# A change to a kernel

A Trainium2 kernel in raw Bass. Each change is traced through the code before it is run; then its result is given, and at the end why.

## The inputs

From the reference program:

~~~python
D_MODEL = 2048
BATCH = 1
SEQ = 256
DEPTH = 1
MEM_LEN = 256
ROPE_THETA = 500000.0
EPS = 1e-6
Q_BLOCK = 128
NEG = -1e30
NSA_HEADS = 16
NSA_KV_HEADS = 4
NSA_HPG = NSA_HEADS // NSA_KV_HEADS
NSA_DK = 96
NSA_DV = 64
NSA_ROT = NSA_DK // 4
CMP_BLOCK = 32
CMP_STRIDE = 16
SEL_BLOCK = 64
SEL_TOPK = 16
WINDOW = 512
MLA_HEADS = 16
MLA_NOPE = 64
MLA_ROPE = 32
MLA_DV = 64
MLA_Q_RANK = 512
MLA_KV_RANK = 256
XA_HEADS = 4
XA_DIM = 128
D_FF = 4 * D_MODEL
SPLITS = (NSA_HEADS * NSA_DK,
          NSA_KV_HEADS * NSA_DK, NSA_KV_HEADS * NSA_DV,
          NSA_KV_HEADS * NSA_DK, NSA_KV_HEADS * NSA_DV,
          NSA_KV_HEADS * NSA_DK, NSA_KV_HEADS * NSA_DV,
          NSA_HEADS * 3,
          MLA_Q_RANK, MLA_KV_RANK, MLA_ROPE,
          D_MODEL, D_MODEL)
D_IN = (NSA_HEADS * NSA_DK + 3 * NSA_KV_HEADS * (NSA_DK + NSA_DV) + NSA_HEADS * 3
        + MLA_Q_RANK + MLA_KV_RANK + MLA_ROPE + 2 * D_MODEL)
PLE_DIM = 256
HEAD_DIM = 128
ATTN_HEADS = 8
def setup_inputs(seed=0):
    out = dict(first_inputs(seed))
    for name, value in second_inputs(seed + 1).items():
        if name != "x":
            out[name + "_2"] = value
    return out
def setup_inputs(seed=0):
    import zlib
    import numpy as np
    out = dict(_drawn_inputs(seed))
    spreads = {}
    factors = {'g_mix': 7.244,
     'cmp_pos_k': 8.0,
     'cmp_pos_v': 8.0,
     'mla_g_q': 8.0,
     'mla_g_kv': 8.0,
     'g_xattn': 8.0,
     'g_mem': 8.0,
     'g_mlp': 2.667,
     'q_norm_2': 8.0,
     'k_norm_2': 8.0,
     'g_ret_2': 3.051,
     'g_ple_2': 22.522,
     'b_ple_gate_2': 200.0}
    for name, (base, spread) in spreads.items():
        noise = np.random.default_rng([zlib.crc32(name.encode()), seed]).standard_normal(out[name].shape)
        drawn = base * np.exp(spread * noise) if base else spread * noise
        out[name] = __import__('jax').numpy.asarray(drawn.astype(out[name].dtype))
    for name, factor in factors.items():
        out[name] = (out[name] * factor).astype(out[name].dtype)
    return out
~~~

## The kernel

This version passes the check below. Parts that the changes do not touch are left out, as marked.

~~~python
from contextlib import ExitStack
import numpy as np
import concourse.bass as bass
from concourse import mybir
F32 = mybir.dt.float32
F32R = mybir.dt.float32r
BF16 = mybir.dt.bfloat16
ALU = mybir.AluOpType
ACT = mybir.ActivationFunctionType
AX = mybir.AxisListType
ds = bass.ds
P = 128
SEQ = 256
TT = SEQ // P
D = 2048
KT = D // P
COLS = 512
GKT = 4
GSIZE = GKT * COLS
RAW = 4
SPLIT = 2
EPS = 1e-6
NEG = -1e30
HEADS, KVH, DK, DV = 16, 4, 96, 64
HPG = HEADS // KVH
# ... lines 26 to 32 left out
O_GN = O_VW + KVH * DV
O_CQ = O_GN + 3 * HEADS
QR, KVR, ROPE = 512, 256, 32
O_CKV = O_CQ + QR
O_KR = O_CKV + KVR
QKV = O_KR + ROPE
O_GA, O_GB = QKV, QKV + D
ROTA = DK // 4
NOPE = 64
CB, CS = 32, 16
NC = (SEQ - CB) // CS + 1
# ... lines 44 to 88 left out
    for name, (at, n) in CONST.items():
        one[:, at:at + n] = np.asarray(parts[name], f32).reshape(P, n)
    two = np.zeros((P, NCONST2), f32)
# ... lines 92 to 94 left out
    for tq, tk in ((0, 0), (1, 0), (1, 1)):
# ... lines 96 to 101 left out
    for name, (at, n) in CONST2.items():
# ... lines 103 to 108 left out
    def val(self, name, off=0, div=1, mul=1):
        v = (self.n[name] + off) // div * mul
        if self.i is None:
            return v
        assert self.step[name] % div == 0
        return self.i * (self.step[name] // div * mul) + v
# ... lines 115 to 131 left out
def plan_items():
    items = []
    def add(kind, **what):
        n = sum(x["kind"] == kind for x in items)
        p = sum(x["kind"] in ("attn", "ret") for x in items)
        u = sum(x["kind"] in ("attn", "ret", "cmp") for x in items)
        items.append(dict(kind=kind, n=n, p=p, u=u, **what))
        return n
# ... lines 140 to 143 left out
        kind, g = groups[i]
        return [("q", kind, g, i % 2), ("k", kind, g, i % 2)]
    for what, kind, g, slot in preps(0):
        last = add("prep", what=what, fam=kind, g=g, slot=slot)
    for i, (kind, g) in enumerate(groups):
        nxt, need = preps(i + 1), last + 1
        if nxt:
# ... lines 151 to 161 stand in the diff
                last = add("prep", what=what, fam=k2, g=g2, slot=s2)
    first = len(items)
    for what in "kq":
        last = add("prep", what=what, fam="xa", g=0, slot=0)
    for pair in (0, 1):
# ... lines 167 to 169 left out
    for what, kind, g, slot in preps(0):
        last = add("prep", what=what, fam=kind, g=g, slot=slot)
    for i, (kind, g) in enumerate(groups):
        nxt, need = preps(i + 1), last + 1
        if i == 0:
            what, k2, g2, s2 = nxt.pop(0)
            last = add("prep", what=what, fam=k2, g=g2, slot=s2)
        for pair in (0, 1):
            add("ret" if kind == "ret" else "attn", fam=kind, g=g, slot=i % 2, pair=pair, br=0, need=need)
            if nxt:
                what, k2, g2, s2 = nxt.pop(0)
                last = add("prep", what=what, fam=k2, g=g2, slot=s2)
    return items, (range(0, first), range(first, second), range(second, len(items)))
# ... lines 183 to 188 stand in the diff
    total = 471
    ctx = ExitStack()
    with ctx:
        base = -(-nc.sbuf_base // 64) * 64
        KB = 1024
# ... lines 194 to 199 left out
        A_AT, B_AT, H_AT, W_AT = 64 * KB, 96 * KB, 128 * KB, 144 * KB
# ... lines 201 to 205 left out
        qkv = sb("qkv", [P, TT, QKV], F32, W_AT)
# ... lines 207 to 211 left out
        chi = sb("chi", [P, 6, SEQ], F32R, H_AT)
        clo = sb("clo", [P, 6, SEQ], F32R, H_AT + 6 * KB)
        qT = sb("qT", [P, 2, 4 * SEQ], F32, H_AT)
        kT = sb("kT", [P, 2, 4 * SEQ], F32, H_AT + 8 * KB)
        kcat = sb("kcat", [P, TT, HEADS, DK], F32, B_AT)
        vm = sb("vm", [P, TT, HEADS * DV], F32, B_AT + 12 * KB)
# ... lines 218 to 256 left out
        pr = sb("pr", [P, TT, D], F32, W_AT + 16 * KB)
# ... lines 258 to 267 left out
        identb = sc("identb", [P], BF16)
        maskb = sc("maskb", [P], BF16)
        gT = sc("gT", [P])
        gT2 = sc("gT2", [14])
# ... lines 272 to 274 left out
        rstd = sc("rstd", [11, TT])
        gsig = sc("gsig", [TT, HEADS, 3])
        kccT = sc("kccT", [NB4], parts=DK)
# ... lines 278 to 280 left out
        csum = sc("csum", [4, 8])
# ... lines 282 to 284 left out
        pc_s = nc.alloc_sbuf_tensor_at("pc_s", [P, TT, HPG, NC], F32, offset=base + B_AT + 21 * KB)
        pc = nc.alloc_sbuf_tensor_at("pc", [P, TT, HPG, 32], F32, offset=base + B_AT + 22 * KB)
# ... lines 287 to 293 left out
        def const(name):
            at, n = CONST[name]
            return con[:, at:at + n]
# ... lines 297 to 300 left out
        acc = [ctx.enter_context(nc.psum_tensor(f"acc{s}", [P, 2 * COLS], F32)) for s in range(2)]
        tb = [ctx.enter_context(nc.psum_tensor(f"tb{s}", [P, 2 * COLS], F32)) for s in range(2)]
        def sem(name):
            return ctx.enter_context(nc.semaphore(name))
# ... lines 305 to 313 left out
        raw_in = [sem(f"raw_in{s}") for s in range(RAW)]
        w_hi, w_lo, mm_done = sem("w_hi"), sem("w_lo"), sem("mm_done")
        acc_free = [sem(f"acc_free{s}") for s in range(2)]
        turn_ready, turn_hi, turned = sem("turn_ready"), sem("turn_hi"), sem("turned")
        small_ready = sem("small_ready")
        ssq_done, var_ready, rstd_ready = sem("ssq_done"), sem("var_ready"), sem("rstd_ready")
        h_ready = sem("h_ready")
        hid_ready = sem("hid_ready")
        a_link, v_link = sem("a_link"), sem("v_link")
        cmp_t, cmp_pos, cmp_h, cmp_in, cmp_th, cmp_g, cmp_o, cmp_end = map(sem, (
            "cmp_t", "cmp_pos", "cmp_h", "cmp_in", "cmp_th", "cmp_g", "cmp_o", "cmp_end"))
        mla_ready, gsig_ready = sem("mla_ready"), sem("gsig_ready")
        front, prep_done, exp_done = sem("front"), sem("prep_done"), sem("exp_done")
        cmp_mask, cmp_sub, cmp_exp = sem("cmp_mask"), sem("cmp_sub"), sem("cmp_exp")
        cmp_p, cmp_pt, cmp_pts, cmp_pv, cmp_done = map(sem, (
            "cmp_p", "cmp_pt", "cmp_pts", "cmp_pv", "cmp_done"))
        max_done, pt_done, pv_done, o_done = map(sem, ("max_done", "pt_done", "pv_done", "o_done"))
        pts_done, ptv_done = sem("pts_done"), sem("ptv_done")
        qk_var, qk_rstd, qk_ready, r_var, r_rstd, r_ready = map(sem, (
# ... lines 333 to 338 stand in the diff
        tok = lambda ap: ap.rearrange("(t p) n -> p t n", p=P)
        block = ctx.enter_context(nc.Block())
# ... lines 341 to 357 left out
        G_FILL, FILL_KT, FILL_COLS = 45, 8, 256
        FILL_UNITS = 2 * KT
# ... lines 360 to 376 stand in the diff
            at, seen = {}, 0
            for m in sorted(FILL):
                for _ in range(FILL[m]):
                    seen += 1
                    if seen % FILL_KT == 0:
# ... lines 382 to 387 stand in the diff
        R_Z = 10
        NSSQ = {R_X: 4, R_CQ: 1, R_CKV: 1, R_MEM: 4}
# ... lines 390 to 393 left out
        def col(n):
            return slice(n * COLS, (n + 1) * COLS)
# ... lines 396 to 398 left out
        def v2(ap):
            return ap.rearrange("p (t n) -> p t n", t=2)
        @block.sync
        def _(sp):
# ... lines 403 to 528 left out
        def _(pe):
            w = Walk()
            def turn(srcs, wait=None, into=None):
                if wait:
                    wait()
                if w.n["turn"] >= 2:
                    pe.wait_ge(turned, w.val("turn", -1))
                for n, src in enumerate(srcs):
                    last = nc.tensor.transpose((into or tb[w.n["turn"] % 2])[:, n * P:(n + 1) * P], src, ident)
                last.then_inc(turn_ready, 1)
                w.n["turn"] += 1
            def pieces(src, c0, n=GKT):
                return [src[:, t, c0 + k * P:c0 + (k + 1) * P] for k in range(n) for t in range(TT)]
            def products(c, n0, cols, hi, lo, kts, slot, goff, gcols, first, last):
                for k, kt in enumerate(kts):
                    for t in range(TT):
                        o = acc[c % 2][:, t * COLS:t * COLS + cols]
                        tt = slice(t * P, (t + 1) * P)
                        wc = slice(k * gcols + goff, k * gcols + goff + cols)
                        st, sp_ = first and k == 0, last and k == len(kts) - 1
                        nc.tensor.matmul(o, hi[:, kt, tt], whi[:, slot, wc], start=st, stop=False)
                        nc.tensor.matmul(o, hi[:, kt, tt], wlo[:, slot, wc], start=False, stop=False)
                        mm = nc.tensor.matmul(o, lo[:, kt, tt], whi[:, slot, wc], start=False, stop=sp_)
                return mm
# ... lines 553 to 556 left out
            def chunk(hi, lo, kts=KT, kt0=0, cols=COLS, hook=None, need=()):
# ... lines 558 to 561 left out
                for j in range(groups):
                    if j in hooks:
                        hooks[j]()
                    if j in need:
                        pe.wait_ge(turned, w.val("turn", -need[j] if isinstance(need, dict) else 0))
                    pe.wait_ge(w_lo, w.val("group", 1))
                    products(w.n["chunk"], 0, cols, hi, lo, [kt0 + j * gk + k for k in range(gk)],
                             w.n["group"] % SPLIT, 0, cols, j == 0, j == groups - 1).then_inc(mm_done, 1)
                    w.n["group"] += 1
                w.n["chunk"] += 1
            AHEAD = {0: 2, 1: 1, 2: 1, 3: 0}
            def two_chunks(hi, lo, kt0, need=True):
                if need:
                    pe.wait_ge(turned, w.val("turn"))
# ... lines 576 to 585 stand in the diff
            def busy(n):
                for _ in range(n):
                    nc.tensor.matmul(tb[1][:, COLS:2 * COLS], junk[:, 0:P], junk[:, :], start=True, stop=True)
# ... lines 589 to 592 left out
            nc.tensor.transpose(tb[1][:, 0:KT], grows[0:KT, :], ident[0:KT, 0:KT]).then_inc(setup, 1)
# ... lines 594 to 708 left out
            def fill(n):
                for u in range(filled[0], filled[0] + n):
# ... lines 711 to 727 left out
                    if k == FILL_KT - 1:
                        last.then_inc(mm_done, 1)
                        w.n["group"] += 1
                filled[0] += n
            def attend(call, ready):
                ms = list(calls[call])
                pe.wait_ge(turned, w.val("turn"))
                c = w.n["chunk"]
                def front_of(m):
# ... lines 737 to 742 left out
                    if it["kind"] == "prep":
                        key = (it["fam"], it["what"])
                        if key in ready:
                            pe.wait_ge(*ready.pop(key))
                        d = DHEAD[it["fam"]]
# ... lines 748 to 763 stand in the diff
                        d = DHEAD[f]
# ... lines 765 to 773 stand in the diff
                                last = nc.tensor.matmul(o[:, SEQ:CAUSAL], k[:, P:SEQ], q[:, P:SEQ],
                                                        start=True, stop=True)
                            elif f == "xa":
                                for t in range(TT):
                                    last = nc.tensor.matmul(o[:, t * SEQ:(t + 1) * SEQ], q[:, t * P:(t + 1) * P],
# ... lines 779 to 788 stand in the diff
                    it = items[m]
                    if it["kind"] == "attn":
# ... lines 791 to 795 left out
                        pr_ = bufs(it["fam"])[2]
# ... lines 797 to 801 left out
                    elif it["kind"] == "cmp":
                        pe.wait_ge(cmp_p, it["n"] + 1)
# ... lines 804 to 807 left out
                def end_of(m):
# ... lines 809 to 822 left out
                    else:
# ... lines 824 to 829 left out
                        for n in range(2):
                            hd = 4 * it["g"] + 2 * it["pair"] + n
                            for t in range(TT):
                                bs = [b for b, (tq, _) in enumerate(BLOCKS[f]) if tq == t]
# ... lines 834 to 839 left out
                for m in range(ms[0], ms[-1] + 3):
                    if m <= ms[-1]:
# ... lines 842 to 856 stand in the diff
                        taken_by(pe, c)
                    if extra:
# ... lines 859 to 964 left out
        NORMS = (R_X, R_CQ, R_CKV, R_MEM, R_XA, R_MLP, R_FIN, R_MIX2, R_FFN2, R_PLE)
# ... lines 966 to 968 left out
        def _(act):
            w = Walk()
            def conv(n):
                for _ in range(n):
                    g = w.n["group"]
                    if w.i is None and g >= total:
                        return
                    act.wait_ge(raw_in[g % RAW], w.val("group", 0, RAW, 16) + 16)
                    if g >= SPLIT:
                        act.wait_ge(mm_done, w.val("group", 1 - SPLIT))
                    n_ = elements(g) if w.i is None else GSIZE
                    nc.scalar.activation(whi[:, g % SPLIT, 0:n_], raw[:, g % RAW, 0:n_], ACT.Copy).then_inc(w_hi, 1)
                    w.n["group"] += 1
            def block_of(n, hook=None, ev=None, early=False):
                def out():
                    act.wait_ge(mm_done, w.val("used", n))
                    ev()
                hooks = hook if isinstance(hook, dict) else {n // 2: hook} if hook else {}
                for j in range(n + 1):
                    if j in hooks:
                        hooks[j]()
                    if early and j == n - 1:
                        out()
                    if j < n:
                        conv(1)
                if ev and not early:
                    out()
                w.n["used"] += n
                w.n["chunk"] += 1
            def take(dst, func=ACT.Copy, r=None, cols=COLS, src=lambda s: s, by=None):
                if r == R_Z:
                    act.wait_ge(z_rstd, 1)
                elif r is not None:
                    act.wait_ge(rstd_ready, NORMS.index(r) + 1)
                c = w.n["chunk"]
                for t in range(TT):
                    scale = 1.0 if r is None else rstd[:, r, t:t + 1]
                    last = nc.scalar.activation(dst(t), src(acc[c % 2][:, t * COLS:t * COLS + cols]), func, scale=scale)
                last.then_inc(by or acc_free[c % 2], 1)
            def turn(hi, kt0, n=GKT, g=None, src=None):
                act.wait_ge(turn_ready, w.val("turn", 1))
                src = src or tb[w.n["turn"] % 2]
                if g is None:
                    last = nc.scalar.activation(hi[:, kt0:kt0 + n, :].rearrange("p k n -> p (k n)"),
                                                src[:, 0:n * SEQ], ACT.Copy)
                else:
                    for k in range(n):
                        last = nc.scalar.activation(hi[:, kt0 + k, :], src[:, k * SEQ:(k + 1) * SEQ], ACT.Copy,
                                                    scale=g[:, k:k + 1])
                last.then_inc(turn_hi, 1)
                w.n["turn"] += 1
# ... lines 1020 to 1061 left out
            for c in range(2):
                conv(1)
                act.wait_ge(mm_done, 7 + c)
# ... lines 1065 to 1071 left out
            def gelu(s):
                d = (DK, DV)[s]
                act.wait_ge(cmp_h, s + 1)
                nc.scalar.activation(hid[0:d, s, 3, 0:NB4], tb[s][0:d, 0:NB4], ACT.Gelu_apprx_tanh).then_inc(cmp_g, 1)
            def latent_squares(o, n, r, c):
                taken_by(act, c - 1)
                taken_by(act, c)
                for t in range(TT):
                    square(qkv[:, t, o:o + n], r, t, 0)
            act.wait_ge(small_ready, 5)
# ... lines 1082 to 1090 stand in the diff
            for n in range(3):
                block_of(1, ev=lambda: take(lambda t: qm[:, t, col(n)], r=R_CQ))
            for t in range(TT):
# ... lines 1094 to 1109 stand in the diff
                    last = nc.scalar.activation(gb0[:, t, half * FILL_COLS:(half + 1) * FILL_COLS],
                                                tb[1][:, COLS + t * FILL_COLS:COLS + (t + 1) * FILL_COLS],
                                                ACT.Copy, scale=rstd[:, R_X, t:t + 1])
# ... lines 1113 to 1121 stand in the diff
                        between[m]()
                    if call == 0:
                        fill_step(m)
                    if m - 1 in calls[call] and items[m - 1]["kind"] == "attn":
                        f, p = items[m - 1]["fam"], items[m - 1]["p"]
                        pt = {"xa": probTx, "nsa": probT, "mla": probT}.get(f, probT2)
                        act.wait_ge(pt_done, items[m - 1]["n"] + 1)
                        nc.scalar.activation(pt[:, p % 2, 0, :], tb[0][:, 0:len(BLOCKS[f]) * P],
                                             ACT.Copy).then_inc(pts_done, 1)
# ... lines 1131 to 1135 left out
                    if it["kind"] == "prep":
                        q_, k_ = {"xa": (qTx, kTx), "nsa": (qT, kT), "mla": (qT, kT)}.get(f, (qT2, kT2))
# ... lines 1138 to 1145 stand in the diff
                        nc.scalar.activation(pc_s[:, :, :, :], pc_s[:, :, :, :], ACT.Exp).then_inc(cmp_exp, 1)
                    elif it["kind"] == "attn":
                        act.wait_ge(max_done, it["n"] + 1)
                        pr_ = {"xa": probx, "nsa": prob, "mla": prob}.get(f, prob2)
                        p = it["p"]
                        for n in range(2):
# ... lines 1152 to 1159 stand in the diff
            attend(0)
            def gates(i, last=False):
# ... lines 1162 to 1255 left out
                        turn(ahi, 12, 2)
                    block_of(pairs, (lambda: ple_turn(n - 1)) if last else None)
# ... lines 1258 to 1265 stand in the diff
                    for m, (t, c) in enumerate(LAST):
                        c = slice(c.start - 3 * COLS, c.stop - 3 * COLS)
# ... lines 1268 to 1273 left out
        def _(dve):
            w = Walk()
            V = nc.vector
            def link(ins):
                ins.then_inc(v_link, 1)
                w.n["link"] += 1
            def linked():
                dve.wait_ge(v_link, w.val("link"))
            def conv(n):
                for _ in range(n):
                    g = w.n["group"]
                    if w.i is None and g >= total:
                        return
                    dve.wait_ge(w_hi, w.val("group", 1))
                    n_ = elements(g) if w.i is None else GSIZE
                    V.tensor_tensor(wlo[:, g % SPLIT, 0:n_], raw[:, g % RAW, 0:n_],
                                    whi[:, g % SPLIT, 0:n_].bitcast(F32), ALU.subtract).then_inc(w_lo, 1)
                    w.n["group"] += 1
            def block_of(n, hook=None, ev=None, early=False):
                def out():
                    dve.wait_ge(mm_done, w.val("used", n))
                    c = w.n["chunk"]
                    ev(acc[c % 2], acc_free[c % 2])
                hooks = hook if isinstance(hook, dict) else {n // 2: hook} if hook else {}
                for j in range(n + 1):
                    if j in hooks:
                        hooks[j]()
                    if early and j == n - 1:
                        out()
                    if j < n:
                        conv(1)
                if ev and not early:
                    out()
                w.n["used"] += n
                w.n["chunk"] += 1
            def turn(hi, lo, kt0, n=GKT, g=None, src=None):
                dve.wait_ge(turn_hi, w.val("turn", 1))
                src = src or tb[w.n["turn"] % 2]
                if g is None:
                    flat = lambda x: x[:, kt0:kt0 + n, :].rearrange("p k n -> p (k n)")
                    last = V.tensor_tensor(flat(lo), src[:, 0:n * SEQ], flat(hi).bitcast(F32), ALU.subtract)
                else:
                    for k in range(n):
                        last = V.scalar_tensor_tensor(lo[:, kt0 + k, :], src[:, k * SEQ:(k + 1) * SEQ],
                                                      g[:, k:k + 1], hi[:, kt0 + k, :].bitcast(F32),
                                                      ALU.mult, ALU.subtract)
                last.then_inc(turned, 1)
                w.n["turn"] += 1
            def variance(r, size):
                dve.wait_ge(ssq_done, squares_before_end(r))
                n = NSSQ.get(r, 4)
                if n > 1:
                    link(V.tensor_reduce(var[:, r, :], ssq[:, r, :, 0:n], AX.X, ALU.add))
                    linked()
                    src = var[:, r, :]
                else:
                    src = ssq[:, r, :, 0]
                link(V.tensor_scalar(var[:, r, :], src, 1.0 / size, EPS, ALU.mult, ALU.add))
                linked()
                V.reciprocal(var[:, r, :], var[:, r, :]).then_inc(var_ready, 1)
# ... lines 1334 to 1410 left out
            def cmp_out():
# ... lines 1412 to 1418 left out
                last.then_inc(cmp_end, 1)
# ... lines 1420 to 1427 left out
            bh = ROPE // 2
            kr = qkv[:, :, O_KR:QKV]
# ... lines 1430 to 1444 stand in the diff
                    for c in (C_UQ + 1, C_UQ + 2):
                        taken_by(dve, c)
# ... lines 1447 to 1450 left out
                dve.wait_ge(mm_done, 37)
                V.tensor_copy(kcat[:, :, :, NOPE:DK], kr.unsqueeze(2).to_broadcast([P, TT, HEADS, ROPE])
                              ).then_inc(mla_ready, 1)
# ... lines 1454 to 1464 left out
            def front_of(m):
                it = items[m]
# ... lines 1467 to 1496 stand in the diff
                if it["kind"] == "attn":
                    pt = {"xa": probTx, "nsa": probT, "mla": probT}.get(f, probT2)
# ... lines 1499 to 1505 stand in the diff
                    V.tensor_tensor(probT2[:, p % 2, :, :], v2(acc[bank(m)][:, :])[:, :, 0:CAUSAL], dec, ALU.mult
                                    ).then_inc(ptv_done, 1)
# ... lines 1508 to 1511 left out
            def end_of(m):
                it = items[m]
                if it["kind"] == "cmp":
                    dve.wait_ge(cmp_p, it["n"] + 1)
# ... lines 1516 to 1523 left out
                        dve.wait_ge(gsig_ready, 1)
                    link(V.tensor_tensor(csum[:, 3, :].rearrange("p (t h) -> p t h", t=TT),
# ... lines 1526 to 1541 stand in the diff
                    at = 0 if m in calls[0] else u % 2 * COLS
                    dve.wait_ge(pv_done, u + 1)
                    src = tb[1][:, at:at + 4 * dv].rearrange("p (n t d) -> p n t d", n=2, t=TT)
                    if f == "ret":
                        V.tensor_copy(o_view(it), src).then_inc(o_done, 1)
                        return
                    linked()
                    if u:
                        dve.wait_ge(o_done, u)
# ... lines 1551 to 1553 left out
                    if f == "nsa":
                        hd = 4 * it["g"] + 2 * it["pair"]
                        link(V.tensor_tensor(rinv[:, 1, :].rearrange("p (n t) -> p n t", t=TT), r,
                                             gsig[:, :, hd:hd + 2, it["br"]].rearrange("p t h -> p h t"), ALU.mult))
# ... lines 1558 to 1564 stand in the diff
                    else:
                        V.tensor_tensor(o_view(it), src, k, ALU.mult).then_inc(o_done, 1)
            def head_sums_of(m):
                it = items[m]
                at = 4 * it["g"] + 2 * it["pair"]
                dve.wait_ge(o_done, it["u"] + 1)
# ... lines 1571 to 1576 left out
            def attend(call, between={}):
                ms = calls[call]
                for m in range(ms[0], ms[-1] + 3):
                    if m in between:
                        between[m]()
                    if m <= ms[-1]:
                        front_of(m)
                    steps = [(end_of, m - 2), (middle_of, m - 1)]
                    if m - 1 in ms and items[m - 1]["kind"] == "ret":
                        steps.reverse()
# ... lines 1587 to 1597 stand in the diff
                block_of(4)
                mixed_turn = lambda n: (lambda: turn(mhi, mlo, 4 * n)) if last else None
                block_of(2, mixed_turn(0), ev=lambda s, done: (
                    dve.wait_ge(acc_free[(w.n["chunk"] - 1) % 2], w.val("chunk", -1, 2) + 1),
                    V.tensor_tensor(out_(), v2(s[:, :]), sga[:, :, :], ALU.mult).then_inc(done, 1)))
                block_of(4, mixed_turn(1))
                def second(s, done):
                    c = w.n["chunk"]
                    dve.wait_ge(acc_free[(c - 1) % 2], w.val("chunk", -1, 2) + 1)
                    dve.wait_ge(acc_free[c % 2], w.val("chunk", -2, 2) + 1)
                    link(V.tensor_tensor(sgb[:, :, :], v2(s[:, :]), sgb[:, :, :], ALU.mult))
                    linked()
                    V.tensor_tensor(out_(), out_(), sgb[:, :, :], ALU.add).then_inc(done, 1)
# ... lines 1611 to 1763 left out
            def gud(pairs=4, first=False, last=False):
                for n in range(pairs):
                    def gate(s, done):
                        dve.wait_ge(gate_sig, w.val("gate", 1))
                        for t in range(TT):
                            ins = V.scalar_tensor_tensor(gsl[:, t, :], s[:, t * COLS:(t + 1) * COLS],
# ... lines 1770 to 1772 left out
                    def up(s, done):
                        dve.wait_ge(acc_free[(w.n["chunk"] - 1) % 2], w.val("chunk", -1, 2) + 1)
                        for t in range(TT):
                            ins = V.scalar_tensor_tensor(hid1[n % 2][:, t, :], s[:, t * COLS:(t + 1) * COLS],
                                                         rstd[:, R_FFN2, t:t + 1], gsl[:, t, :], ALU.mult, ALU.mult)
                        ins.then_inc(done, 1)
# ... lines 1779 to 1787 left out
                    block_of(pairs, (lambda: ple_turn(n - 1)) if last else None, add_h(n), early=last)
            w.n["gate"] = 2
# ... lines 1790 to 1799 stand in the diff
                link(V.tensor_tensor(gu[n % 2][:, :, :], gu[n % 2][:, :, :], pr[:, :, col(n)], ALU.mult))
                linked()
                V.tensor_tensor(h[:, :, col(n)], h[:, :, col(n)], gu[n % 2][:, :, :], ALU.add).then_inc(out_ready, 1)
            for n in range(3):
                def logits(s, done):
                    if n == 0:
                        dve.wait_ge(rstd_ready, len(NORMS))
# ... lines 1807 to 1858 left out
~~~

## The check

Each version is built for the chip and then run in the instruction-level simulator with its race detector on. The run must end, and the outputs must be finite and agree with the reference within bounds. A version can fail by a data race, a semaphore race, a deadlock, NaN or inf, wrong values, a read of memory that it has not written, or a refusal by the build. The simulator fills memory that was never written with NaN and refuses most reads of bytes that still belong to an earlier tile. The race detector takes semaphore waits and drains, with what follows from them, as order. Queue order serves between TensorE's matmuls and transposes, except in the row-tile case below; on another engine it does not order a compute instruction's write after an earlier compute instruction's read, whatever the distance. It also counts as data races, when nothing orders them, two engines on one PSUM bank and 32-partition quadrant, reads included; two matmuls from different row tiles of one tiling mode into one bank and quadrant; and two Pool instructions in which different Q7 cores both read or both write the same 16 partitions, the cores being counted from each operand's start partition. A wait on an engine's compute instruction covers its earlier compute instructions. Most reads of SBUF or PSUM bytes last written under another tensor's name are refused, padding included.

## Change 1, to the kernel above

~~~diff
--- before.py
+++ after.py
@@ -151,11 +151,12 @@
             what, k2, g2, s2 = nxt.pop(0)
             last = add("prep", what=what, fam=k2, g=g2, slot=s2)
         if kind == "nsa":
-            add("cmp", g=g, slot=i % 2, need=need)
             todo = [(pair, br) for br in (1, 2) for pair in (0, 1)]
         else:
             todo = [(pair, 0) for pair in (0, 1)]
         for j, (pair, br) in enumerate(todo):
+            if kind == "nsa" and j == 2:
+                add("cmp", g=g, slot=i % 2)
             add("attn", fam=kind, g=g, slot=i % 2, pair=pair, br=br, need=need)
             if nxt and j == 0:
                 what, k2, g2, s2 = nxt.pop(0)
@@ -183,6 +184,12 @@
 DHEAD = {"nsa": DK, "mla": NOPE + ROPE, "xa": XD, "moba": D2, "ret": D2}
 VHEAD = {"nsa": DV, "mla": DV, "xa": XD, "moba": D2, "ret": D2}
 BLOCKS = {f: ((0, 0), (1, 0), (1, 1)) for f in ("nsa", "mla", "moba", "ret")}
+KC_AT, KS_AT, KW_AT = 1, 16, 16 + SEQ
+def score_cols(it, t):
+    if it["fam"] == "nsa" and it["br"] == 1:
+        return ((16, 16 + P), (32 + P, 32 + 3 * P))[t]
+    bs = [b for b, (tq, _) in enumerate(BLOCKS[it["fam"]]) if tq == t]
+    return bs[0] * P, (bs[-1] + 1) * P
 BLOCKS["xa"] = ((0, 0), (0, 1), (1, 0), (1, 1))
 def build(nc, a, out):
     items, calls = plan_items()
@@ -333,6 +340,7 @@
             "qk_var", "qk_rstd", "qk_ready", "r_var", "r_rstd", "r_ready"))
         gate_sig, out_ready, z_rstd = sem("gate_sig"), sem("out_ready"), sem("z_rstd")
         fill_free, gate_b0 = sem("fill_free"), sem("gate_b0")
+        mm_half = sem("mm_half")
         def ktiles(w):
             return w.rearrange("(kt p) n -> p kt n", p=P)
         win, win2 = ktiles(a["w_in"]), ktiles(a["w_in_2"])
@@ -360,17 +368,8 @@
         ga0 = qkv[:, :, O_CQ:O_CQ + COLS]
         gb0 = qkv[:, :, O_KC:O_KC + COLS]
         def fill_plan():
-            plan = {m: 1 for m in range(3)}
-            for m in calls[0]:
-                if items[m]["kind"] == "cmp":
-                    plan.update({m: 1, m + 1: 1, m + 3: 1})
-                elif items[m].get("fam") == "mla" and items[m]["kind"] == "attn":
-                    plan[m] = 1
-            late = [m for m in range(calls[0][-1] - 14, calls[0][-1] + 1) if m not in plan]
-            for m in late:
-                if sum(plan.values()) < FILL_UNITS - 2:
-                    plan[m] = 1
-            plan[calls[0][-1] + 1] = FILL_UNITS - 2 - sum(plan.values())
+            plan = {m: 1 for m in calls[0] if m < 2 or items[m]["kind"] != "prep"}
+            assert sum(plan.values()) == FILL_UNITS - 2
             return plan
         FILL = fill_plan()
         def fill_ends():
@@ -382,6 +381,8 @@
                         at[m] = seen // FILL_KT
             return at
         FILL_ENDS = fill_ends()
+        def fronts(m):
+            return sum(it["kind"] != "cmp" for it in items[:m + 1])
         def taken_by(eng, c):
             eng.wait_ge(acc_free[c % 2], c // 2 + 1)
         R_X, R_CQ, R_CKV, R_XA, R_MEM, R_MLP, R_FIN, R_MIX2, R_FFN2, R_PLE = range(10)
@@ -576,10 +577,9 @@
                 pe.wait_ge(w_lo, w.val("group", 1))
                 for half in range(2):
                     fresh()
-                    mm = products(w.n["chunk"], 0, COLS, hi, lo, [kt0, kt0 + 1], w.n["group"] % SPLIT,
-                                  half * COLS, 2 * COLS, True, True)
+                    products(w.n["chunk"], 0, COLS, hi, lo, [kt0, kt0 + 1], w.n["group"] % SPLIT,
+                             half * COLS, 2 * COLS, True, True).then_inc(mm_done if half else mm_half, 1)
                     w.n["chunk"] += 1
-                mm.then_inc(mm_done, 1)
                 w.n["group"] += 1
             def x_turn(n):
                 turn(pieces(h, n * COLS), lambda: pe.wait_ge(x_in[n], 16))
@@ -748,16 +748,7 @@
                         for n, src in enumerate(src_of(it)):
                             last = nc.tensor.transpose(s[0:d, n * P:(n + 1) * P], src, ident)
                     elif it["kind"] == "cmp":
-                        if "cmp" in ready:
-                            pe.wait_ge(*ready.pop("cmp"))
-                        pe.wait_ge(prep_done, it["need"])
-                        g = it["g"]
-                        for t in range(TT):
-                            for n in range(HPG):
-                                last = nc.tensor.matmul(
-                                    s[:, (t * HPG + n) * 16:(t * HPG + n) * 16 + NC],
-                                    qT[0:DK, it["slot"], n * SEQ + t * P:n * SEQ + (t + 1) * P],
-                                    kccT[:, g * NC:(g + 1) * NC], start=True, stop=True)
+                        return
                     else:
                         pe.wait_ge(prep_done, it["need"])
                         f = it["fam"]
@@ -765,9 +756,9 @@
                         q_, k_ = bufs(f)[:2]
                         for n in range(2):
                             hl = 2 * it["pair"] + n
-                            kl = it["br"] - 1 if f == "nsa" else hl
+                            k0 = (KS_AT, KW_AT)[it["br"] - 1] if f == "nsa" else hl * SEQ
                             q = q_[0:d, it["slot"], hl * SEQ:(hl + 1) * SEQ]
-                            k = k_[0:d, it["slot"], kl * SEQ:(kl + 1) * SEQ]
+                            k = k_[0:d, it["slot"], k0:k0 + SEQ]
                             o = s[:, n * COLS:(n + 1) * COLS]
                             if it["kind"] == "ret":
                                 nc.tensor.matmul(o[:, 0:SEQ], k[:, 0:P], q, start=True, stop=True)
@@ -779,10 +770,14 @@
                                                             k, start=True, stop=True)
                             else:
                                 for t in range(TT):
-                                    at, nk = t * P, (t + 1) * P
-                                    nc.tensor.matmul(o[:, at:at + nk], q[:, t * P:(t + 1) * P], k[:, 0:nk],
+                                    at, end = score_cols(it, t)
+                                    nk = end - at
+                                    if it["br"] == 1:
+                                        at, nk = at - NC, nk + NC
+                                        k = k_[0:d, it["slot"], KC_AT:KS_AT + SEQ]
+                                    nc.tensor.matmul(o[:, at:end], q[:, t * P:(t + 1) * P], k[:, 0:nk],
                                                      start=True, stop=False)
-                                    last = nc.tensor.matmul(o[:, at + nk - P:at + nk], identb[:, :], maskb[:, :],
+                                    last = nc.tensor.matmul(o[:, end - P:end], identb[:, :], maskb[:, :],
                                                             start=False, stop=True)
                     last.then_inc(front, 1)
                 def middle_of(m):
@@ -842,15 +837,15 @@
                         front_of(m)
                     if ms[0] <= m - 2:
                         end_of(m - 2)
+                    if ms[0] <= m - 1 <= ms[-1]:
+                        middle_of(m - 1)
                     if call == 0:
                         fill(FILL.get(m, 0))
-                    if ms[0] <= m - 1 <= ms[-1]:
-                        middle_of(m - 1)
                 for m in ms[-2:]:
                     pe.wait_ge(*released(m))
             def attended(call):
                 pe.wait_ge(o_done, items[calls[call][-1]]["u"] + 1)
-            attend(0, {("nsa", "q"): (cmp_in, 2), "cmp": (cmp_end, 1), ("mla", "q"): (mla_ready, 1)})
+            attend(0, {("nsa", "q"): (cmp_in, 2), ("mla", "q"): (mla_ready, 1)})
             def turn_chunk(src, n, c=None, extra=None):
                 def wait():
                     if c is not None:
@@ -1082,9 +1077,8 @@
             block_of(4, ev=lambda: take(lambda t: qkv[:, t, col(6)], r=R_X))
             block_of(4, {3: lambda: (gelu(0), gelu(1))}, lambda: take(lambda t: qkv[:, t, col(7)], r=R_X))
             last = QKV - 8 * COLS
-            block_of(4, {2: lambda: latent_squares(O_CQ, QR, R_CQ, 7)},
-                     ev=lambda: take(lambda t: qkv[:, t, 8 * COLS:QKV], r=R_X, cols=last))
-            block_of(4, {1: lambda: turn(chi, 0, 4, gT2[:, 0:4]),
+            block_of(4, ev=lambda: take(lambda t: qkv[:, t, 8 * COLS:QKV], r=R_X, cols=last))
+            block_of(4, {1: lambda: (turn(chi, 0, 4, gT2[:, 0:4]), latent_squares(O_CQ, QR, R_CQ, 7)),
                          2: lambda: (turn(chi, 4, 2, gT2[:, 4:6]), latent_squares(O_CKV, KVR, R_CKV, 8)),
                          3: lambda: (root(R_CQ), root(R_CKV))},
                      ev=lambda: take(lambda t: ga0[:, t, :], ACT.Sigmoid, R_X))
@@ -1094,16 +1088,14 @@
                 last = nc.scalar.activation(gsig[:, t, :, :].rearrange("p h b -> p (h b)"),
                                             qkv[:, t, O_GN:O_GN + 3 * HEADS], ACT.Sigmoid)
             last.then_inc(gsig_ready, 1)
-            def two(dst, r=None, src=lambda s: s):
-                act.wait_ge(mm_done, w.val("used", 1))
-                for half in range(2):
-                    take(lambda t: dst(t, half), r=r, src=src)
-                    w.n["chunk"] += 1
+            def two(n, dst, r=None, src=lambda s: s):
+                act.wait_ge(mm_half, n)
+                take(dst, r=r, src=src)
+                w.n["chunk"] += 2
                 conv(1)
                 w.n["used"] += 1
-            two(lambda t, half: kcat[:, t, 8 * half:8 * half + 8, 0:NOPE], R_CKV,
-                lambda s: s.rearrange("p (h d) -> p h d", d=NOPE))
-            two(lambda t, half: vm[:, t, col(half)], R_CKV)
+            two(1, lambda t: kcat[:, t, 0:8, 0:NOPE], R_CKV, lambda s: s.rearrange("p (h d) -> p h d", d=NOPE))
+            two(2, lambda t: vm[:, t, col(0)], R_CKV)
             def fill_out(half):
                 act.wait_ge(mm_done, G_FILL + 2 * half + 2)
                 for t in range(TT):
@@ -1113,9 +1105,9 @@
                 last.then_inc(fill_free, 1)
             def fill_step(m):
                 if m - 1 in FILL_ENDS:
-                    conv(1)
                     if FILL_ENDS[m - 1] == 2:
                         fill_out(0)
+                    conv(1)
             def attend(call, between={}):
                 for m in [*calls[call], calls[call][-1] + 1]:
                     if m in between:
@@ -1138,8 +1130,15 @@
                         n = 2 * SEQ if (f, it["what"]) == ("nsa", "k") else 4 * SEQ
                         d = DHEAD[f]
                         scale = d ** -0.5 if it["what"] == "q" and f != "ret" else 1.0
-                        act.wait_ge(front, m + 1)
-                        nc.scalar.activation((q_ if it["what"] == "q" else k_)[0:d, it["slot"], 0:n],
+                        k0 = 0
+                        if (f, it["what"]) == ("nsa", "k"):
+                            k0 = KS_AT
+                            if it["g"] == 0:
+                                act.wait_ge(cmp_end, 1)
+                            nc.scalar.activation(kT[0:d, it["slot"], KC_AT:KS_AT],
+                                                 kccT[:, it["g"] * NC:(it["g"] + 1) * NC], ACT.Copy)
+                        act.wait_ge(front, fronts(m))
+                        nc.scalar.activation((q_ if it["what"] == "q" else k_)[0:d, it["slot"], k0:k0 + n],
                                              s[0:d, 0:n], ACT.Copy, scale=scale).then_inc(prep_done, 1)
                     elif it["kind"] == "cmp":
                         act.wait_ge(cmp_sub, it["n"] + 1)
@@ -1152,8 +1151,9 @@
                             for t in range(TT):
                                 bs = [b for b, (tq, _) in enumerate(BLOCKS[f]) if tq == t]
                                 at, end = bs[0] * P, (bs[-1] + 1) * P
+                                c0, c1 = score_cols(it, t)
                                 last = nc.scalar.activation(
-                                    pr_[:, p % 2, n, at:end], s[:, n * COLS + at:n * COLS + end], ACT.Exp,
+                                    pr_[:, p % 2, n, at:end], s[:, n * COLS + c0:n * COLS + c1], ACT.Exp,
                                     bias=negmax[:, p % 2, n * TT + t:n * TT + t + 1],
                                     accum_out=sums[:, p % 4, n * TT + t:n * TT + t + 1])
                         last.then_inc(exp_done, 1)
@@ -1258,8 +1258,8 @@
             gud(first=True)
             gud()
             gud(3, last=True)
-            two(lambda t, half: pr[:, t, col(half)])
-            two(lambda t, half: pr[:, t, col(2 + half)])
+            two(3, lambda t: pr[:, t, col(0)])
+            two(4, lambda t: pr[:, t, col(2)])
             for n in range(4):
                 block_of(4, (lambda: (ple_turn(3), root(R_PLE))) if n == 0 else None)
                 if n == 3:
@@ -1430,15 +1430,26 @@
             def kr_rope():
                 taken_by(dve, 8)
                 rope(kr[:, :, 0:bh], kr[:, :, bh:ROPE], cs["cosb"], cs["sinb"], scratch(rtmp, TT, bh))
-            block_of(4, {1: cmp_out, 2: lambda: variance(R_CQ, QR)})
-            block_of(4, {1: lambda: turn(chi, clo, 0, 4, gT2[:, 0:4]), 2: lambda: turn(chi, clo, 4, 2, gT2[:, 4:6]),
+            block_of(4, {1: cmp_out})
+            block_of(4, {1: lambda: turn(chi, clo, 0, 4, gT2[:, 0:4]),
+                         2: lambda: (turn(chi, clo, 4, 2, gT2[:, 4:6]), variance(R_CQ, QR)),
                          3: lambda: (variance(R_CKV, KVR), kr_rope())})
             for _ in range(3):
                 block_of(1)
-            for _ in range(2):
+            def second_half(dst, r=None, src=lambda s: s):
+                dve.wait_ge(mm_done, w.val("used", 1))
+                c = w.n["chunk"] + 1
+                if r is not None:
+                    dve.wait_ge(rstd_ready, NORMS.index(r) + 1)
+                for t in range(TT):
+                    o, s = dst(t), src(acc[c % 2][:, t * COLS:(t + 1) * COLS])
+                    ins = V.tensor_copy(o, s) if r is None else V.tensor_scalar(o, s, rstd[:, r, t:t + 1], None, ALU.mult)
+                ins.then_inc(acc_free[c % 2], 1)
                 conv(1)
                 w.n["used"] += 1
                 w.n["chunk"] += 2
+            second_half(lambda t: kcat[:, t, 8:16, 0:NOPE], R_CKV, lambda s: s.rearrange("p (h d) -> p h d", d=NOPE))
+            second_half(lambda t: vm[:, t, col(1)], R_CKV)
             def mla_operands(t):
                 qr = qm[:, :, :].rearrange("p t (h d) -> p t h d", d=DK)
                 if t < TT:
@@ -1467,30 +1478,34 @@
                 s = acc[bank(m)]
                 if it["kind"] == "attn":
                     p, f = it["p"], it["fam"]
-                    dve.wait_ge(front, m + 1)
+                    dve.wait_ge(front, fronts(m))
+                    b4 = const("cadd").rearrange("p (t c) -> p t c", t=TT).unsqueeze(1).to_broadcast([P, 2, TT, NC])
                     for t in range(TT):
-                        bs = [b for b, (tq, _) in enumerate(BLOCKS[f]) if tq == t]
-                        src = v2(s[:, :])[:, :, bs[0] * P:(bs[-1] + 1) * P]
+                        src = v2(s[:, :])[:, :, slice(*score_cols(it, t))]
+                        if t and f == "nsa" and it["br"] == 1:
+                            linked()
+                            mine = slice(2 * it["pair"], 2 * it["pair"] + 2)
+                            link(V.tensor_tensor(
+                                pc_s[:, :, mine, :].rearrange("p t h c -> p h t c"),
+                                v2(s[:, :])[:, :, 0:2 * (16 + P)].rearrange("p h (t c) -> p h t c", t=TT)[:, :, :, KC_AT:KS_AT],
+                                b4, ALU.add))
                         last = V.tensor_reduce(
                             negmax[:, p % 2, :].rearrange("p (n t) -> p n t", t=TT)[:, :, t], src,
                             AX.X, ALU.max, negate=True)
                     last.then_inc(max_done, 1)
                 elif it["kind"] == "cmp":
-                    dve.wait_ge(front, m + 1)
-                    sc_ = s[:, 0:TT * HPG * 16].rearrange("p (t h c) -> p t h c", t=TT, h=HPG)[:, :, :, 0:NC]
-                    b4 = lambda n: const(n).rearrange("p (t c) -> p t c", t=TT).unsqueeze(2
-                        ).to_broadcast([P, TT, HPG, NC])
                     fl = lambda x: x.rearrange("p t h c -> p (t h) c")
                     wide = lambda x: x.unsqueeze(2).to_broadcast([P, TT * HPG, NC])
                     linked()
-                    V.tensor_tensor(pc_s[:, :, :, :], sc_, b4("cadd"), ALU.add).then_inc(cmp_mask, 1)
-                    dve.wait_ge(cmp_mask, it["n"] + 1)
                     link(V.tensor_reduce(csum[:, 0, :], fl(pc_s[:, :, :, :]), AX.X, ALU.max))
                     linked()
                     V.tensor_tensor(fl(pc_s[:, :, :, :]), fl(pc_s[:, :, :, :]), wide(csum[:, 0, :]), ALU.subtract
                                     ).then_inc(cmp_sub, 1)
-                    dve.wait_ge(cmp_exp, it["n"] + 1)
-                    V.tensor_tensor(pc[:, :, :, 0:NC], pc_s[:, :, :, :], b4("cmul"), ALU.mult).then_inc(cmp_p, 1)
+            def probs_of(m):
+                it = items[m]
+                b4 = const("cmul").rearrange("p (t c) -> p t c", t=TT).unsqueeze(2).to_broadcast([P, TT, HPG, NC])
+                dve.wait_ge(cmp_exp, it["n"] + 1)
+                V.tensor_tensor(pc[:, :, :, 0:NC], pc_s[:, :, :, :], b4, ALU.mult).then_inc(cmp_p, 1)
             def middle_of(m):
                 it = items[m]
                 f, p, u = it.get("fam"), it["p"], it["u"]
@@ -1499,7 +1514,7 @@
                     dve.wait_ge(pt_done, it["n"] + 1)
                     V.tensor_copy(pt[:, p % 2, 1, :], tb[0][:, COLS:COLS + len(BLOCKS[f]) * P]).then_inc(ptv_done, 1)
                 elif it["kind"] == "ret":
-                    dve.wait_ge(front, m + 1)
+                    dve.wait_ge(front, fronts(m))
                     dve.wait_ge(pv_done, u - 1)
                     hd = 4 * it["g"] + 2 * it["pair"]
                     dec = const2("decay").rearrange("p (h n) -> p h n", h=H2)[:, hd:hd + 2, :]
@@ -1526,16 +1541,15 @@
                                          csum[:, 2, :].rearrange("p (t h) -> p t h", t=TT),
                                          gsig[:, :, HPG * it["g"]:HPG * (it["g"] + 1), 0], ALU.mult))
                     dve.wait_ge(pv_done, it["u"] + 1)
-                    at = 0
+                    dve.wait_ge(o_done, it["u"])
                     linked()
                     g = it["g"]
-                    for t in range(TT):
-                        o = qkv[:, t, g * HPG * DV:(g + 1) * HPG * DV].rearrange("p (h d) -> p h d", d=DV)
-                        src = tb[1][:, at + t * HPG * DV:at + (t + 1) * HPG * DV].rearrange(
-                            "p (h d) -> p h d", d=DV)
-                        k = csum[:, 3, t * HPG:(t + 1) * HPG].unsqueeze(2).to_broadcast([P, HPG, DV])
-                        ins = V.tensor_tensor(o, src, k, ALU.mult)
-                    ins.then_inc(o_done, 1)
+                    o = qkv[:, :, g * HPG * DV:(g + 1) * HPG * DV]
+                    src = tb[1][:, 0:TT * HPG * DV]
+                    each = src.rearrange("p (h d) -> p h d", d=DV)
+                    link(V.tensor_tensor(each, each, csum[:, 3, :].unsqueeze(2).to_broadcast([P, TT * HPG, DV]), ALU.mult))
+                    linked()
+                    V.tensor_tensor(o, o, v2(src), ALU.add).then_inc(o_done, 1)
                 elif it["kind"] in ("attn", "ret"):
                     f, u = it["fam"], it["u"]
                     dv = VHEAD[f]
@@ -1558,7 +1572,7 @@
                         linked()
                         r = rinv[:, 1, :].rearrange("p (n t) -> p n t", t=TT)
                     k = r.unsqueeze(3).to_broadcast([P, 2, TT, dv])
-                    if f == "nsa":
+                    if f == "nsa" and it["br"] == 2:
                         link(V.tensor_tensor(o_tmp[:, :, :, :], src, k, ALU.mult))
                         linked()
                         V.tensor_tensor(o_view(it), o_view(it), o_tmp[:, :, :, :], ALU.add).then_inc(o_done, 1)
@@ -1587,11 +1601,13 @@
                     for step, k in steps:
                         if k in ms:
                             step(k)
+                    if m in ms and items[m]["kind"] == "cmp":
+                        probs_of(m)
                     if m - 2 in ms and items[m - 2]["kind"] == "ret":
                         head_sums_of(m - 2)
                     if call == 0 and m - 1 in FILL_ENDS:
                         conv(1)
-            at = next(m for m in calls[0] if items[m]["kind"] == "cmp" and items[m]["g"] == 2)
+            at = next(m for m in calls[0] if items[m]["kind"] == "attn" and items[m]["g"] == 2)
             attend(0, {at + 2 * t: lambda t=t: mla_operands(t) for t in range(TT + 1)})
             def gates(i, last=False):
                 out_ = lambda: mixed[:, :, col(i) if isinstance(i, int) else ds(i * COLS, COLS)]
@@ -1790,10 +1806,8 @@
             gud(first=True)
             gud()
             gud(3, last=True)
-            for _ in range(2):
-                conv(1)
-                w.n["used"] += 1
-                w.n["chunk"] += 2
+            second_half(lambda t: pr[:, t, col(1)])
+            second_half(lambda t: pr[:, t, col(3)])
             dve.wait_ge(ple_in, 32)
             def finish(n):
                 dve.wait_ge(gate_sig, 2 + 11 + n + 1)
~~~

### Trace

1. Hunks in order.
 - Plan: `cmp` moves behind both branch-1 `attn` items of its group and loses `need`.
 - `KC_AT, KS_AT, KW_AT` = 1, 16, 272, and `score_cols`.
 - Semaphore `mm_half`.
 - `fill_plan` rewritten; `fronts` counts items other than `cmp`.
 - `two_chunks`: half 0 increments `mm_half`, half 1 `mm_done`.
 - PE `front_of`: `cmp` returns; branch-1 scores take compressed and selected keys together into `acc`.
 - PE loop: `middle_of` before `fill`; the `cmp` ready entry goes.
 - ACT: CQ squares later; `two` takes half 0; `fill_out` before `conv`; k prep copies `kccT` into `kT`; Exp reads `score_cols`.
 - DVE: `variance(R_CQ)` later; `second_half`; `pc_s` filled from attention scores; `probs_of`; `cmp` output added to `o`; branch 1 stores.

2. Score geometry. For t=0, `score_cols` gives (16,144); `at - NC` = 1 and nk = 143, so `k[:, 0:143]` is kT columns 1..143 and the output is o[1:144]. For t=1, (160,416) becomes o[145:416] with nk = 271, which is kT columns 1..271. The masks land on 16:144 and 288:416. Each output fits its 512-column bank. The second `start=True` clears bits of that bank, but t=0's group is already closed, and the Trainium skill's PSUM page says only bits are cleared, not data. Window keys are columns 272:528, and the k prep writes 16:528 plus 1:16. Column 0 is never read.

3. Does the `pc_s` slice meet those columns? `[:, :, 0:288]` with t=2 has pitch 144, and 1:16 gives columns 1..15 and 145..159: exactly the compressed scores. `mine` is heads 0,1 then 2,3. Columns 0 and 144 are not read. There is one PSUM input and the constant is in SBUF, which is legal for VectorE. The PSUM read precedes `last.then_inc(max_done, 1)` on DVE, so ACT's Exp, which waits `max_done`, does not meet it on the bank.

4. Is the early `kccT` copy, placed before `act.wait_ge(front, fronts(m))`, ordered? For g=0, `cmp_end` orders the DVE writes of `kccT`. kT slot 0 lies at H_AT+8 KB, over `clo` (H_AT+6..12 KB). Item 0 is the q prep, on which ACT waited front ≥ 1; that PE transpose follows the products that read `clo` and the `turned` wait. For group 2 into slot 0, the item before its k prep is group 1's first attention. ACT's exp there waited `max_done`, which waited `front`, behind all group-0 score matmuls. Both the overlay and the slot reuse are covered. `prep_done` on the later copy covers the first for PE.

5. Counts. `front` gains one per item other than `cmp`; `fronts(m)` counts the same prefix, including across calls. DVE attention, DVE retention and ACT prep all use it. Fill: 16 NSA attentions, 4 `cmp`, 8 MLA attentions and items 0 and 1 make 30; `FILL_UNITS - 2` = 32 - 2 = 30, so the assertion holds.

6. Can the reordered fill stall? Units end at counts 8, 16 and 24. PE iteration m' issues the last unit of group 2; ACT at m'+1 waits `mm_done`, evacuates by `fill_out(0)`, then converts. PE's `middle_of(m')` needs ACT's exp of m', already issued. A later fill comes after that middle, and none of ACT's work at the start of m'+1 depends on it. Fill writes tb[1]'s second bank, while head outputs in call 0 use its first. No cycle appears.

7. The compressed item at iteration m. DVE's `front_of` does `linked()`, max, subtract, `cmp_sub`. ACT first copies pt of m-1, then Exp and `cmp_exp`. DVE runs `end_of(m-2)` and `middle_of(m-1)`, then `probs_of` waits `cmp_exp` and increments `cmp_p`. PE needs `cmp_p` only in `middle_of(m)` at iteration m+1. The DVE waits at m rest on PE's iteration-m end and middle, which need exp of m-1 and earlier. It runs through. The next group's `pc_s` write follows `dve.wait_ge(cmp_p, it["n"] + 1)` in `end_of`, closing the same-engine write after read.

8. `cmp_mask` loses its only printed increment. Does any waiter remain? The printed self-wait goes with it, and no other printed line waits on it. The body of `released` is left out, so what it gives for `cmp` cannot be settled here; this remains a risk of deadlock.

9. `gsig_ready` is waited in `cmp`'s end, yet branch-1 ends now read `gsig` first. Is that a race? They wait `pv_done`; that PE work followed `exp_done` on ACT, and ACT wrote `gsig` before `attend(0)`. The chain orders it.

10. Output accumulation. Branch 1 pairs 0 and 1 store all four heads through `o_view`; `cmp` waits `o_done` ≥ u, scales tb[1][:,0:512] in place, links, then adds. Layout (t h d) matches `v2` (t, 256) and `csum` order (t h). Branch 2 then adds after its own `o_done` wait. Each head receives three terms. No read precedes the first store.

11. Halves. ACT waits `mm_half` 1..4 and frees half 0; DVE waits `mm_done` and frees half 1, on the other `acc` tensor. Increment totals per `acc_free` stay the same, and both engines still advance `chunk` by 2. `kcat` and `vm` reach PE through the later `prep_done`, and DVE's halves through `mla_ready`, whose instruction follows them. For the scaled half, `rstd_ready` is waited before `rstd` is read.

12. Latent norm. Squares of CQ keep their place before those of CKV, so `ssq_done` order holds. DVE does `variance(R_CQ)` at hook 2 and CKV at 3; ACT's roots sit at hook 3. The Sigmoid into `ga0`, which overlays O_CQ, still comes after. `mla_operands` starts at group 2's first attention, so its third call is at +4, while the first MLA q prep sits after that group's seven items or later.

13. Forecast: the riskiest new access is the `kccT` copy into `kT` ahead of the `front` wait, closed by the q prep's `front` wait for g=0 and by `act.wait_ge(max_done, it["n"] + 1)` later. The unprinted `released` leaves the main doubt. The printed lines point to a pass.

Verdict before the run: it passes the check (chance of passing: 66 in 100).

### Result

The version passed the check. It also gave the right result on a Trainium2 chip.

## Why change 1 passed

A near version deadlocked:

~~~text
DeadlockException: Deadlock detected!
simulate(): machine quiescent with 57 timeline(s) still parked — deadlock:
  core 0 I-13602: parked on SemWait { wait: SyncWait { sync_type: semaphore, id: 134, ant_name: Some("mm_done"), wait_mode: sem_ge_imm, wait_value: Some(37), wait_reg: None }, receive_overhead_ns: 8 }
  core 0 I-1470: parked on SemWait { wait: SyncWait { sync_type: semaphore, id: 171, ant_name: Some("pv_done"), wait_mode: sem_ge_imm, wait_value: Some(28), wait_reg: None }, receive_overhead_ns: 8 }
[cut]
~~~

From that version to this one:

~~~diff
--- before.py
+++ after.py
@@ -1431,6 +1431,7 @@
                 taken_by(dve, 8)
                 rope(kr[:, :, 0:bh], kr[:, :, bh:ROPE], cs["cosb"], cs["sinb"], scratch(rtmp, TT, bh))
-            block_of(4, {1: cmp_out, 2: lambda: variance(R_CQ, QR)})
-            block_of(4, {1: lambda: turn(chi, clo, 0, 4, gT2[:, 0:4]), 2: lambda: turn(chi, clo, 4, 2, gT2[:, 4:6]),
+            block_of(4, {1: cmp_out})
+            block_of(4, {1: lambda: turn(chi, clo, 0, 4, gT2[:, 0:4]),
+                         2: lambda: (turn(chi, clo, 4, 2, gT2[:, 4:6]), variance(R_CQ, QR)),
                          3: lambda: (variance(R_CKV, KVR), kr_rope())})
             for _ in range(3):
~~~

The easiest place to break was the latent-norm handshake. On ACT, `latent_squares(O_CQ, QR, R_CQ, 7)` moves from hook 2 of one four-group block to hook 1 of the next. `variance` on DVE opens with `dve.wait_ge(ssq_done, squares_before_end(r))`, so it must move too; the passing version puts `variance(R_CQ, QR)` at hook 2 of that next block.

The near version left it at hook 2 of the earlier block. DVE would park there with two of that block's four `conv` calls undone. Those calls convert the next block's first two groups: without their `w_lo`, PE cannot start the next block's products. ACT passes that block's `ev`, but it must also pass the next block's first `conv`, behind `act.wait_ge(mm_done, w.val("group", 1 - SPLIT))`, before it reaches the squares. So DVE waits for ACT, ACT for PE, PE for DVE.

The message shows `mm_done` short of 37 and `pv_done` short of 28. It is cut and does not print the `ssq_done` wait; the wait for `mm_done` at 37 is ACT's in the next block's first `conv`, a member of the cycle, and the one for `pv_done` is a downstream waiter. The differing lines only move this `variance`.

In the passing order DVE has made all of the earlier block's `conv` calls and two of the next block's, and ACT needs no more to reach the squares. The deciding rule comes from the code: each engine meets its waits in program order. The chip run was right too.

The trace in hindsight. The deciding place is step 12, and it is thin: it checks that CQ squares precede CKV squares and where the hooks sit. It never runs the `conv`, `w_lo`, `mm_done` loop across the two blocks, which is where the near version deadlocks. Step 13 therefore names another access, the `kccT` copy, as riskiest. The recounts hold: 143 and 271 keys, 16 + 4 + 8 + 2 = 30 units. Step 8's doubt about `released` is settled for the simulator and the chip run by the pass. Steps 6, 7 and 9 lean on PE's `middle_of`, partly left out.

To carry over. When a producer moves to a later hook among blocks that also feed weights, place the consumer's wait by counting which conversions the producer still needs from the waiting engine.
